# Earlier operand preparation for the second feed-forward's seven-product down-projection, with one more of its residuals moved to accumulating DMA

A Trainium2 kernel in Tile, reviewed for correctness before it was run.

## The reference

~~~python
import math
import jax, jax.numpy as jnp
from jax import lax
import numpy as np
D_MODEL = 1024
BATCH = 1
SEQ = 512
DEPTH = 1
CHUNK = 64
N_HEADS = 16
N_KV_HEADS = 4
HEAD_DIM = 64
WINDOW = 128
WINDOW_CHUNKS = WINDOW // CHUNK
N_BUCKETS = 32
MAX_DISTANCE = 128
LRU_WIDTH = D_MODEL
LRU_BLOCKS = 16
LRU_BLOCK = LRU_WIDTH // LRU_BLOCKS
CONV_WIDTH = 4
LRU_C = 8.0
D_FF = 2816
RMS_EPS = 1e-6
Q_W = N_HEADS * HEAD_DIM
KV_W = N_KV_HEADS * HEAD_DIM
IN_W = Q_W + 2 * KV_W + 2 * LRU_WIDTH
N_BRANCHES = 2
NEG_INF = -1e30
kernel_name = "hybrid_rglru_swa_sink_macaron"
def rms_norm(x, g):
    xf = x.astype(jnp.float32)
    y = xf * lax.rsqrt(jnp.mean(xf * xf, axis=-1, keepdims=True) + RMS_EPS)
    return (y * g.astype(jnp.float32)).astype(x.dtype)
def swiglu(x, w1, w3, w2):
    return (jax.nn.silu(x @ w1) * (x @ w3)) @ w2
def t5_bucket(rel):
    nb = N_BUCKETS // 2
    max_exact = nb // 2
    ret = jnp.where(rel > 0, nb, 0)
    n = jnp.abs(rel)
    nf = jnp.maximum(n, 1).astype(jnp.float32)
    large = max_exact + (jnp.log(nf / max_exact) / math.log(MAX_DISTANCE / max_exact)
                         * (nb - max_exact)).astype(jnp.int32)
    large = jnp.minimum(large, nb - 1)
    return ret + jnp.where(n < max_exact, n, large)
def band_rel_bias(table):
    kb = (WINDOW_CHUNKS + 1) * CHUNK
    i = jnp.arange(CHUNK)[:, None]
    j = jnp.arange(kb)[None, :]
    buckets = t5_bucket(j - WINDOW_CHUNKS * CHUNK - i)
    return jnp.transpose(table[buckets], (2, 0, 1))
def causal_conv(x, w, b):
    s = x.shape[1]
    xp = jnp.pad(x, ((0, 0), (CONV_WIDTH - 1, 0), (0, 0)))
    y = b
    for tap in range(CONV_WIDTH):
        y = y + xp[:, tap:tap + s] * w[tap]
    return y
def rg_lru(x, wa, ba, wx, bx, lam):
    b, s, _ = x.shape
    xf = x.astype(jnp.float32)
    xb = xf.reshape(b, s, LRU_BLOCKS, LRU_BLOCK)
    r = jax.nn.sigmoid(jnp.einsum('bshi,hij->bshj', xb, wa.astype(jnp.float32)).reshape(b, s, LRU_WIDTH) + ba)
    ig = jax.nn.sigmoid(jnp.einsum('bshi,hij->bshj', xb, wx.astype(jnp.float32)).reshape(b, s, LRU_WIDTH) + bx)
    log_a = -LRU_C * r * jax.nn.softplus(-lam.astype(jnp.float32))
    a = jnp.exp(log_a)
    u = jnp.sqrt(-jnp.expm1(2.0 * log_a)) * (ig * xf)
    def combine(c1, c2):
        a1, b1 = c1
        a2, b2 = c2
        return a1 * a2, a2 * b1 + b2
    _, h = lax.associative_scan(combine, (a, u), axis=1)
    return h.astype(x.dtype)
def swa_sink_attention(q, k, v, sinks, bias):
    b, s, _ = q.shape
    nc = s // CHUNK
    kb = (WINDOW_CHUNKS + 1) * CHUNK
    rep = N_HEADS // N_KV_HEADS
    qc = q.reshape(b, nc, CHUNK, N_KV_HEADS, rep, HEAD_DIM)
    pad = ((0, 0), (WINDOW_CHUNKS * CHUNK, 0), (0, 0))
    kp = jnp.pad(k, pad).reshape(b, nc + WINDOW_CHUNKS, CHUNK, N_KV_HEADS, HEAD_DIM)
    vp = jnp.pad(v, pad).reshape(b, nc + WINDOW_CHUNKS, CHUNK, N_KV_HEADS, HEAD_DIM)
    kband = jnp.concatenate([kp[:, w:w + nc] for w in range(WINDOW_CHUNKS + 1)], axis=2)
    vband = jnp.concatenate([vp[:, w:w + nc] for w in range(WINDOW_CHUNKS + 1)], axis=2)
    sc = jnp.einsum('bnqgrd,bnkgd->bngrqk', qc, kband).astype(jnp.float32) * (HEAD_DIM ** -0.5)
    sc = sc + bias.astype(jnp.float32).reshape(N_KV_HEADS, rep, CHUNK, kb)
    key_chunk = jnp.arange(nc)[:, None] - WINDOW_CHUNKS + jnp.arange(kb)[None, :] // CHUNK
    valid = key_chunk >= 0
    sc = jnp.where(valid[None, :, None, None, None, :], sc, NEG_INF)
    sink = jnp.broadcast_to(sinks.astype(jnp.float32).reshape(1, 1, N_KV_HEADS, rep, 1, 1),
                            sc.shape[:-1] + (1,))
    p = jax.nn.softmax(jnp.concatenate([sc, sink], axis=-1), axis=-1)[..., :-1]
    o = jnp.einsum('bngrqk,bnkgd->bnqgrd', p.astype(vband.dtype), vband)
    return o.reshape(b, s, Q_W)
def setup_inputs(seed: int = 0) -> dict:
    key = jax.random.key(seed)
    ks = jax.random.split(key, 32)
    f32 = jnp.float32
    L, D = DEPTH, D_MODEL
    def nrm(k, shape, scale):
        return jax.random.normal(k, shape, f32) * scale
    def gain(k):
        return 1.0 + 0.05 * jax.random.normal(k, (L, D), f32)
    a0 = jax.random.uniform(ks[10], (L, LRU_WIDTH), f32, 0.9, 0.999)
    return {
        "x": jax.random.normal(ks[0], (BATCH, SEQ, D), f32),
        "ffn1_pre_g": gain(ks[1]),
        "ffn1_w1": nrm(ks[2], (L, D, D_FF), D ** -0.5),
        "ffn1_w3": nrm(ks[3], (L, D, D_FF), D ** -0.5),
        "ffn1_w2": nrm(ks[4], (L, D_FF, D), D_FF ** -0.5),
        "ffn1_post_g": gain(ks[5]),
        "mix_pre_g": gain(ks[6]),
        "w_in": nrm(ks[7], (L, D, IN_W), D ** -0.5),
        "conv_w": nrm(ks[8], (L, CONV_WIDTH, LRU_WIDTH), CONV_WIDTH ** -0.5),
        "conv_b": nrm(ks[9], (L, LRU_WIDTH), 0.02),
        "rg_a_w": nrm(ks[11], (L, LRU_BLOCKS, LRU_BLOCK, LRU_BLOCK), LRU_BLOCK ** -0.5),
        "rg_a_b": nrm(ks[12], (L, LRU_WIDTH), 0.1),
        "rg_x_w": nrm(ks[13], (L, LRU_BLOCKS, LRU_BLOCK, LRU_BLOCK), LRU_BLOCK ** -0.5),
        "rg_x_b": nrm(ks[14], (L, LRU_WIDTH), 0.1),
        "lru_lambda": jnp.log(a0) - jnp.log1p(-a0),
        "w_lru_out": nrm(ks[15], (L, LRU_WIDTH, D), LRU_WIDTH ** -0.5),
        "attn_sinks": nrm(ks[16], (L, N_HEADS), 0.5),
        "rel_bias": nrm(ks[17], (N_BUCKETS, N_HEADS), 0.5),
        "w_attn_out": nrm(ks[18], (L, Q_W, D), Q_W ** -0.5),
        "w_gate": nrm(ks[19], (L, D, N_BRANCHES * D), D ** -0.5),
        "b_gate": nrm(ks[20], (L, N_BRANCHES * D), 0.1),
        "w_o": nrm(ks[21], (L, D, D), D ** -0.5),
        "mix_post_g": gain(ks[22]),
        "ffn2_pre_g": gain(ks[23]),
        "ffn2_w1": nrm(ks[24], (L, D, D_FF), D ** -0.5),
        "ffn2_w3": nrm(ks[25], (L, D, D_FF), D ** -0.5),
        "ffn2_w2": nrm(ks[26], (L, D_FF, D), D_FF ** -0.5),
        "ffn2_post_g": gain(ks[27]),
    }
def reference(x, ffn1_pre_g, ffn1_w1, ffn1_w3, ffn1_w2, ffn1_post_g, mix_pre_g, w_in, conv_w, conv_b,
              rg_a_w, rg_a_b, rg_x_w, rg_x_b, lru_lambda, w_lru_out, attn_sinks, rel_bias, w_attn_out,
              w_gate, b_gate, w_o, mix_post_g, ffn2_pre_g, ffn2_w1, ffn2_w3, ffn2_w2, ffn2_post_g):
    b, s, d = x.shape
    bias = band_rel_bias(rel_bias)
    splits = [Q_W, Q_W + KV_W, Q_W + 2 * KV_W, Q_W + 2 * KV_W + LRU_WIDTH]
    h = x
    for l in range(DEPTH):
        f = swiglu(rms_norm(h, ffn1_pre_g[l]), ffn1_w1[l], ffn1_w3[l], ffn1_w2[l])
        h = h + 0.5 * rms_norm(f, ffn1_post_g[l])
        u = rms_norm(h, mix_pre_g[l])
        q, k, v, xr, xg = jnp.split(u @ w_in[l], splits, axis=-1)
        xr = causal_conv(xr, conv_w[l], conv_b[l])
        hr = rg_lru(xr, rg_a_w[l], rg_a_b[l], rg_x_w[l], rg_x_b[l], lru_lambda[l])
        y_a = (hr * jax.nn.gelu(xg)) @ w_lru_out[l]
        y_b = swa_sink_attention(q, k, v, attn_sinks[l], bias) @ w_attn_out[l]
        g = jax.nn.sigmoid(u @ w_gate[l] + b_gate[l]).reshape(b, s, N_BRANCHES, d)
        merged = g[:, :, 0] * y_a + g[:, :, 1] * y_b
        h = h + rms_norm(merged @ w_o[l], mix_post_g[l])
        f = swiglu(rms_norm(h, ffn2_pre_g[l]), ffn2_w1[l], ffn2_w3[l], ffn2_w2[l])
        h = h + 0.5 * rms_norm(f, ffn2_post_g[l])
    return h
_drawn_inputs = setup_inputs
def setup_inputs(seed=0):
    import zlib
    import numpy as np
    out = dict(_drawn_inputs(seed))
    spreads = {}
    factors = {'rg_a_b': 3.773, 'attn_sinks': 8.0, 'ffn2_post_g': 3.935}
    for name, (base, spread) in spreads.items():
        noise = np.random.default_rng([zlib.crc32(name.encode()), seed]).standard_normal(out[name].shape)
        drawn = base * np.exp(spread * noise) if base else spread * noise
        out[name] = __import__('jax').numpy.asarray(drawn.astype(out[name].dtype))
    for name, factor in factors.items():
        out[name] = (out[name] * factor).astype(out[name].dtype)
    return out
~~~

## The kernel before

This version passed the check below.

Parts that the change does not touch are left out, as marked.

~~~python
from contextlib import ExitStack
import numpy as np
import concourse.bass as bass
import concourse.tile as tile
from concourse import mybir
from concourse._compat import with_exitstack
from concourse.masks import make_identity
F32 = mybir.dt.float32
F32R = mybir.dt.float32r
AF = mybir.ActivationFunctionType
ALU = mybir.AluOpType
P = 128
SEQ = 512
D = 1024
KT = D // P
D_FF = 2816
FT = D_FF // P
NT = SEQ // P
N_HEADS = 16
N_KV = 4
HD = 64
N_BUCKETS = 32
EPS = 1e-6
NEG = -1e30
NREL = 383
# ... lines 26 to 40 left out
def hybrid_layer(ctx: ExitStack, tc: tile.TileContext, a: dict, out: bass.AP):
    nc = tc.nc
    act, dve, pool, pe, sp = nc.scalar, nc.vector, nc.gpsimd, nc.tensor, nc.sync
    cp = ctx.enter_context(tc.tile_pool(name="cp", bufs=1))
    sm = ctx.enter_context(tc.tile_pool(name="sm", bufs=4))
    sb = ctx.enter_context(tc.tile_pool(name="sb", bufs=NSLOT))
    pp = ctx.enter_context(tc.tile_pool(name="pp", bufs=8, space=bass.MemoryType.PSUM))
    uid = [0]
    def slot(shape, dt=F32, name="s"):
        uid[0] += 1
        return sb.tile(shape, dt, tag="slot", name=f"{name}_{uid[0]}")
    def bank(name="ps"):
        uid[0] += 1
        return pp.tile([P, 512], F32, tag="ps", name=f"{name}_{uid[0]}")
    def small(w, name="m", bufs=4):
        uid[0] += 1
        return sm.tile([P, w], F32, tag=f"sm{w}", name=f"{name}_{uid[0]}", bufs={1: 11, 4: 12}.get(w, bufs))
    def f32(ap):
        return ap.bitcast(F32)
    ident = cp.tile([P, P], F32, name="ident")
    vec = cp.tile([P, V_N], F32, name="vec")
    chalf = cp.tile([P, KT], F32, name="chalf")
    cneg = cp.tile([P, KT], F32, name="cneg")
    bhalf = cp.tile([P, 4 * KT + 8], F32, name="bhalf")
    bxh = cp.tile([P, 2, KT], F32, name="bxh")
    veps = cp.tile([P, NT], F32, name="veps")
    cp.tile([P, 168], F32, name="gap")
    sm.tile([P, 240], F32, name="gap2", bufs=1)
    uT = cp.tile([P, 2, KT, SEQ], F32R, name="uT")
# ... lines 70 to 124 left out
    def split_to(n):
        while st["split"] < min(n, len(order)) and st["split"] not in paired:
# ... lines 127 to 141 left out
            st["split"] += 1
    def get(nm, i, ahead=2, rawahead=3):
        k = st["get"]
        assert order[k] == (nm, i), (order[k], nm, i)
# ... lines 146 to 155 left out
    def point(flush=False):
        now[0] += 1
        while True:
            first = min((d[0] for d in due), default=None)
            if first is None or (first > now[0] and not flush):
                return
            item = min(d for d in due if d[0] == first) if flush else min((d for d in due if d[0] <= now[0]), key=lambda d: d[1:])
# ... lines 163 to 167 left out
    def mm_feat(ps, w, c0=0, c1=SEQ, xh=None, xl=None, ks=range(KT)):
        wh, wl = w
        for k in ks:
            s = slice(k * P, (k + 1) * P)
            h_ = uT[:, 0, k, c0:c1] if xh is None else xh[k][:, c0:c1]
            l_ = uT[:, 1, k, c0:c1] if xl is None else xl[k][:, c0:c1]
            pe.matmul(ps[:, c0:c1], wh[:, s], h_, start=k == 0 and c0 == 0, stop=False, skip_group_check=True)
            pe.matmul(ps[:, c0:c1], wl[:, s], h_, start=False, stop=False, skip_group_check=True)
            pe.matmul(ps[:, c0:c1], wh[:, s], l_, start=False, stop=k == KT - 1, skip_group_check=True)
            if c1 - c0 == SEQ and k % 4 == 3:
                point()
    def unit(nm, i, **kw):
        w = get(nm, i)
        ps = bank("f")
        mm_feat(ps, w, **kw)
        return ps
# ... lines 184 to 191 left out
    NEWT = -0.5 * D**0.5
# ... lines 193 to 217 left out
    def post_norm(acc, t, gpost, scale, dst, after=None, last=False, eps=D * EPS, mid=None, part=None, ns=(0, 1)):
# ... lines 219 to 223 left out
        for j, n in enumerate(ns):
            c, x, o = cs[n], acc[n], part and part[n]
            if o is not None:
                dve.tensor_tensor(out=o, in0=x, in1=o, op=ALU.add)
                x = o
# ... lines 229 to 262 left out
    def transpose_mm(hg):
        banks = []
        for half in range(2):
            ps = bank("tr")
            for k in range(4):
                kk = half * 4 + k
# ... lines 269 to 287 left out
    def tok_gemm(nm, xs, n, R, gpost_name, scale, gpre_name, first, x_to=None, xf=None, spill=False, then=None, eps=None, pre=None):
        F = n - R
        acc = {}
        w = {}
        def accs(t):
            if t not in acc:
                acc[t] = [bank("acc"), bank("acc")]
            return acc[t]
        x_to = x_to or (lambda k: None)
        if pre:
            pre.run()
            acc.update(pre.accs)
        else:
            both = min(2, F)
            for k in range(both):
                x_to(k + 1)
                w[k] = get(nm, k, ahead=both - k + 1)
            for tt in ((0, 1), (2, 3)):
                for k in range(both):
                    for t in tt:
                        mm_tok(accs(t), xs[k], t, w[k], k == 0, False)
                        if t % 2:
                            point()
            for k in range(both, F):
                x_to(k + 2)
                w[k] = get(nm, k, ahead=2 + (R - 2) * (k + 1) // F)
                for t in range(NT):
                    mm_tok(accs(t), xs[k], t, w[k], k == 0, False)
                    if t % 2:
                        point()
        point(True)
        tail = list(pre.hid.seq) if pre else list(range(F, n))
        for i, k in enumerate(tail):
            x_to(F + i + 1)
            w[k] = get(nm, k, ahead=max(0, len(tail) - 1 - i), rawahead=2)
        gpost = bcast(gpost_name)
        gpre = bcast(gpre_name) if gpre_name else None
        if gpre_name:
            pool.tensor_scalar(out=gpre, in0=gpre, scalar1=NEWT, scalar2=None, op0=ALU.mult)
        us, trs = {}, {}
        ep = lambda t: D * EPS if eps is None else eps[:, t : t + 1]
        split_to(st["get"] + len(first))
        dma_to(st["split"] + 2)
        for t in range(NT):
            for n_ in range(2):
                for k in tail:
                    new = k == tail[0] and (t > 1 and n_ == 1 if pre else k == 0)
                    mm_tok(accs(t), xs[k], t, w[k], new, k == tail[-1], (n_,), bool(pre))
            if not gpre_name:
                o = slot([P, D], name="o")
                def store(nn, c, t=t, o=o):
                    sp.dma_start(out=out[t * P : (t + 1) * P, c], in_=o[:, c])
                post_norm(acc[t], t, gpost, scale * NEWT, o, store, t == NT - 1, part=pre and pre.part(t))
                continue
            if t == NT - 1:
# ... lines 343 to 345 left out
            if t == NT - 2:
                transpose_out(trs[t - 1], t - 1)
            us[t] = norms(acc[t], t, gpost, scale, gpre, spill, ep(t), part=pre and pre.part(t))
            if t == 1:
                transpose_out(trs[t - 1], t - 1, xf)
        if not gpre_name:
            return
        t = NT - 1
        ws, bs = [], []
        def start(ks=range(KT)):
            i = len(bs)
            ws.append(get(*first[i], ahead=len(first) - 1 - i, rawahead=2))
            bs.append(bank("f"))
            if i < len(first) - 1:
                mm_feat(bs[i], ws[i], 0, 256, ks=ks)
        def between():
# ... lines 362 to 365 left out
        mm_feat(bs[0], ws[0], 0, 256, ks=range(3, KT))
        us[t] = norms(acc[t], t, gpost, scale, gpre, spill, ep(t), between, pre and pre.part(t))
        transpose_out(trs[t - 1], t - 1, parts=(1,))
        transpose_xf(trs[t - 2], t - 2, xf, (1,))
# ... lines 370 to 390 left out
    def silu_mul(ps1, ps3, t=None, out=None):
        t = t or slot([P, 2, SEQ], name="sw")
        act.activation(t[:, 0, :], ps1, AF.Silu)
        out = t[:, 1, :] if out is None else out
        dve.tensor_tensor(out=out, in0=ps3, in1=t[:, 0, :], op=ALU.mult)
        return out
    class Hidden:
        def __init__(self, seq):
            self.seq, self.f, self.t, self.done, self.eo = seq, {}, {}, 0, {}
        def place(self, f, own=None):
            if f in self.seq:
                return own
            g = f // 4
            if g not in self.eo:
                self.eo[g] = [slot([P, 2, SEQ], name="hEO") for _ in range(2)]
            return self.eo[g][f % 2][:, f // 2 % 2, :]
        def to(self, n):
            while self.done < min(n, len(self.seq)) and self.seq[self.done] in self.f:
                k = self.seq[self.done]
                hT = slot([P, 2, SEQ], F32R, name="hT")
                split2(hT[:, 0, :], hT[:, 1, :], self.f.pop(k))
                self.t[k] = hT
                self.done += 1
        def __getitem__(self, k):
            return self.t[k]
    class Halves:
        OPERANDS = {"m1": ("b11", 0, 0), "m2": ("b21", 1, 0), "m5": ("b12", 0, 1), "m6": ("b22", 0, 0), "m7": ("b11", 0, 1),
                    "m3": ("b22", 1, 0), "m4": ("b21", 1, 1)}
        BANK = {"m1": "bu", "m6": "bu", "m7": "bu", "m4": "bu", "m5": "bx", "m3": "bx", "m2": "bc"}
        def __init__(self, nm, hid, hooks, gs, names):
            self.nm, self.hid, self.hooks, self.gs, self.names = nm, hid, hooks, gs, names
            self.G = G = len(gs)
            self.loads = [(b, i) for bs in (("b11", "b12"), ("b22", "b21")) for i in range(G) for b in bs]
            if G > 4:
                self.loads[2 * G :] = [(b, i) for b in ("b22", "b21") for i in range(G)]
            self.cast_at = names.index("m3") * G - 5
            self.raw, self.ops, self.loaded, self.ready = {}, {}, 0, 0
            self.bank, self.c, self.accs, self.cast = {}, {}, {}, {}
        def src(self, b, i):
            src = a[self.nm]
            row = (4 * self.gs[i] + int(b[1]) - 1) * P
            return bass.AP(tensor=src.tensor, offset=src.offset + row * D + 512 * (int(b[2]) - 1), ap=[[D, P], [2 * P * D, 2], [1, 512]])
        def load(self, n):
            while self.loaded < min(n, len(self.loads)):
                b, i = self.loads[self.loaded]
                self.raw[b, i] = slot([P, 2, 512], name=f"raw_{self.nm}")
                sp.dma_start(out=self.raw[b, i], in_=self.src(b, i))
                self.loaded += 1
        def x(self, i, odd, half):
            return self.hid.eo[self.gs[i]][odd][:, :, half * 256 : half * 256 + 256]
        def T(self, o, p, q, i):
            dve.tensor_tensor(out=self.raw[o, i], in0=self.raw[p, i], in1=self.raw[q, i], op=ALU.subtract)
        def S(self, o, p, q, i, op=ALU.subtract):
            dve.tensor_tensor(out=self.x(i, *o), in0=self.x(i, *p), in1=self.x(i, *q), op=op)
        def t2(self, i):
            self.T("b22", "b22", "b12", i)
            del self.raw["b12", i]
        def sums(self, m, i):
            if m == "m1":
                self.T("b12", "b12", "b11", i)
                self.S((0, 1), (0, 1), (1, 1), i, ALU.add)
            elif m == "m5":
                if i < T2_EARLY:
                    self.t2(i)
                self.S((0, 0), (0, 1), (0, 0), i)
            elif m == "m2":
                if i >= T2_EARLY:
                    self.t2(i)
                self.T("b11", "b22", "b11", i)
                self.S((1, 0), (1, 0), (0, 0), i)
            elif m == "m6":
                self.S((0, 1), (1, 1), (0, 0), i)
                if self.G > 4:
                    self.T("b21", "b21", "b22", i)
                    del self.raw["b22", i]
            elif m == "m7":
                if self.G == 4:
                    self.T("b21", "b21", "b22", i)
                    del self.raw["b22", i]
                del self.raw["b11", i]
            elif m == "m4":
                del self.raw["b21", i]
        def prep(self, n):
            G = self.G
            while self.ready < min(n, 7 * G):
                u = self.ready
                self.ready += 1
                m, i = self.names[u // G], u % G
                self.load(min(4 * G, 2 * G + 1 + u))
                b, odd, half = self.OPERANDS[m]
                again = m == "m3" and G > 4
                hi = self.cast.pop(i) if m == "m3" and not again else slot([P, 2, 512], F32R, name="whi")
                lo = slot([P, 2, 512], F32R, name="wlo")
                if u < U_SLOTS:
                    xs = slot([P, 2, 2, 256], F32R, name="hx")
                else:
                    xs = uT[:, :, (u + 1) % 8, :].rearrange("p e (j c) -> p e j c", j=2)
                if again:
                    split2(hi, lo, self.cast.pop(i))
                elif m == "m3":
                    act.activation(lo, f32(hi), AF.Copy, scale=-1.0)
                    pool.dma_start(out=lo, in_=self.src(b, i), accum_op=ALU.add)
                else:
                    src = self.raw[b, i]
                    act.activation(hi, src, AF.Copy)
                    if m == "m2":
                        act.activation(lo, src, AF.Copy, scale=-1.0)
                        pool.dma_start(out=lo, in_=self.src(b, i), accum_op=ALU.add)
                    elif m == "m6" and i >= self.G - M6_DMA * (G > 4):
                        act.activation(lo, f32(hi), AF.Copy, scale=-1.0)
                        pool.dma_start(out=lo, in_=src, accum_op=ALU.add)
                    else:
                        dve.tensor_tensor(out=lo, in0=src, in1=f32(hi), op=ALU.subtract)
                split2(xs[:, 0, :, :], xs[:, 1, :, :], self.x(i, odd, half))
                self.ops[u] = hi, lo, xs
                if self.cast_at <= u < self.cast_at + G:
                    n = u - self.cast_at
                    if G > 4:
                        self.cast[n] = slot([P, 2, 512], name=f"raw_{self.nm}")
                        sp.dma_start(out=self.cast[n], in_=self.src("b22", n))
                    else:
                        self.cast[n] = slot([P, 2, 512], F32R, name="whi")
                        pool.dma_start(out=self.cast[n], in_=self.src("b22", n))
                self.sums(m, i)
        def unit(self, u, ts=(0, 1)):
            m, i = self.names[u // self.G], u % self.G
            key = self.BANK[m]
            start = key not in self.bank
            if start:
                self.bank[key] = [bank("hw") for _ in range(2)]
            hi, lo, xs = self.ops[u]
            if ts[-1] == 1:
                del self.ops[u]
            for j in range(2):
                for t in ts:
                    ps, c = self.bank[key][t], slice(t * P, (t + 1) * P)
                    pe.matmul(ps, xs[:, 0, j, c], hi[:, j, :], start=start and j == 0, stop=False, skip_group_check=True)
                    pe.matmul(ps, xs[:, 0, j, c], lo[:, j, :], start=False, stop=False, skip_group_check=True)
                    pe.matmul(ps, xs[:, 1, j, c], hi[:, j, :], start=False, stop=i == self.G - 1, skip_group_check=True)
        def out(self, m):
            k, b = {"m1": ("q1", "bu"), "m5": ("q5", "bx"), "m6": ("u", "bu"), "m7": ("q5", "bu")}[m]
            if m != "m7":
                self.c[k] = slot([P, 2, 512], name="hc")
            for t, ps in enumerate(self.bank[b]):
                o = self.c[k][:, t, :]
                if m == "m7":
# ... lines 537 to 540 left out
            if t < 2:
                return [self.c["q1"][:, t, :], self.c["u"][:, t, :]]
            return [None, self.c["q5"][:, t - 2, :]]
        def step(self, u, ts=(0, 1)):
            self.prep(u + LEAD)
            for fn in self.hooks.get(u, ()):
                fn()
            self.unit(u, ts)
            m = self.names[u // self.G]
            if u % self.G == self.G - 1 and m in ("m1", "m5", "m6", "m7"):
                later(0, lambda: self.out(m), 0)
            point()
        def run(self):
            for u in range(7 * self.G):
                self.step(u)
            self.hid.eo.clear()
            for t in range(NT):
                n0 = self.bank["bc" if t < 2 else "bu"][t % 2]
                self.accs[t] = [n0, self.bank["bx"][t] if t < 2 else bank("acc")]
            self.bank.clear()
    def blocks(nm, hid, pairs, late, h_src, gs, names, marks):
        hooks = {u: [] for u in range(7 * len(gs))}
        def tail_tile(n):
            hid.to(n + 1)
            split_to(st["get"] + n + 1)
        def h_back(t):
            h[t] = slot([P, D], name="h")
            sp.dma_start(out=h[t], in_=h_src(t))
        for at_, fn in zip(marks, (lambda n: dma_to(st["get"] + n + 1), tail_tile, h_back)):
            for n, u in enumerate(at_):
                hooks[u].append(lambda n=n, fn=fn: fn(n))
        half = Halves(nm, hid, hooks, gs, names)
        pairs.more = lambda n: half.load(LOAD_PAIRS[n])
        ahead = lambda: half.prep(half.ready + 1)
        end = len(pairs.jobs) - 1
        late[end, 1], late[end, 2 if pairs.R is None else 3] = [ahead], [ahead]
        pairs.run(ahead, late)
        return half
    def last_gemm(nm, hid, half, gpost_name, scale):
        tail, G, w = list(hid.seq), half.G, {}
        gpost = []
        half.hooks[GPOST_AT].append(lambda: gpost.append(bcast(gpost_name)))
        for u in range(5 * G):
            half.step(u)
        for i, k in enumerate(tail):
            w[k] = get(nm, k, ahead=len(tail) - 1 - i, rawahead=0)
        acc = {t: [half.bank["bc"][t], half.bank["bx"][t]] for t in range(2)}
        def classical(t, n, new=False):
            for k in tail:
                mm_tok(acc[t], hid[k], t, w[k], new and k == tail[0], k == tail[-1], (n,), True)
        def norm(t, ns, last=False):
            o = slot([P, D], name="o")
            def store(nn, c):
                sp.dma_start(out=out[t * P : (t + 1) * P, c], in_=o[:, c])
            post_norm(acc[t], t, gpost[0], scale * NEWT, o, store, last, part=half.part(t), ns=ns)
        for t in range(2):
            for n in range(2):
                classical(t, n)
            half.prep(5 * G + LEAD + 1 + t)
            norm(t, (0, 1))
        for u in range(5 * G, 6 * G):
            half.step(u)
        for t in range(2, 4):
            acc[t] = [half.bank["bu"][t - 2], bank("acc")]
            classical(t, 1, True)
        for t in range(2, 4):
            for u in range(6 * G, 7 * G):
                half.step(u, (t - 2,))
            classical(t, 0)
            norm(t, (1, 0), t == 3)
    QH = 4 * P
    def mm_s(wa, x, ps, more=False, mark=True):
        wh, wl = wa
        for k in range(4):
            s = slice(k * P, (k + 1) * P)
            xh, xl = x(0, k), x(1, k)
            first = k == 0 and not more
            pe.matmul(ps, wh[:, s], xh, start=first, stop=False, skip_group_check=True)
            pe.matmul(ps, wl[:, s], xh, start=False, stop=False, skip_group_check=True)
# ... lines 620 to 622 left out
    class Pairs:
        def __init__(self, names, f0, f1, X, hid=None, R=None):
# ... lines 625 to 627 left out
            self.k0 = order.index((self.na, f0))
            self.w, self.c1, self.ready = {}, {}, set()
        def raws(self, m):
            k, more = self.k0 + 2 * len(self.jobs), max(0, m + 1 - len(self.jobs))
            dma_to(min(self.k0 + 2 * m + 2, k) + (0 if self.more else more))
            if self.more and more:
                self.more(more)
        def prep(self, m, i, eng=None):
            if m >= len(self.jobs) or (m, i) in self.ready:
                return
            self.ready.add((m, i))
            k = self.k0 + 2 * m
            if i == 0:
                if k not in loaded or k + 1 not in loaded:
                    self.raws(m)
                s12, s34 = slot([P, 2 * QH], name="S12"), slot([P, 2 * QH], name="S34")
                self.w[m] = {"r": (raws.pop(k), raws.pop(k + 1)), "s": (s12, s34)}
            W = self.w[m]
# ... lines 646 to 658 left out
            if i == 0:
                e = eng or pool
                e.tensor_tensor(out=s12[:, :QH], in0=a21, in1=a22, op=ALU.add)
                e.tensor_tensor(out=s12[:, QH:], in0=s12[:, :QH], in1=a11, op=ALU.subtract)
                if self.R is None:
                    sums34(e)
            elif i == 1:
                halves(both(ra), "a11", "a12")
            elif i == 2:
                if self.R is not None:
                    sums34(dve)
                halves(both(s12), "s1", "s2")
            elif i == 3:
                halves(both(s34), "s3", "s4")
            elif i == 4:
                t = slot([P, 2, QH], F32R, name="w22")
                split2(t[:, 0, :], t[:, 1, :], a22)
# ... lines 676 to 678 left out
        def run(self, tail, hooks={}):
            X = self.X
            assert st["get"] == st["split"] == self.k0, (st, self.k0)
            st["get"] = st["split"] = self.k0 + 2 * len(self.jobs)
            last = silu = lambda: None
            for n, (nm, f) in enumerate(self.jobs):
                W = self.w.pop(n)
# ... lines 686 to 689 left out
                if first:
                    self.c1[f] = c
                bu, bx, bc = (bank("c")[:, :256] for _ in range(3))
                at = lambda i: [f() for f in hooks.get((n, i), ())]
                mm_s(W["a11"], X["b11"], bu)
                act.activation(q1, bu, AF.Copy)
                at(1)
                mm_s(W["s1"], X["t1"], bx)
                act.activation(q5, bx, AF.Copy)
                at(2)
                if self.R is not None:
                    self.prep(n + 1, 1)
                silu = last() or silu
                self.prep(n + 1, 1)
                mm_s(W["s2"], X["t2"], bu, True)
                del W["s1"], W["s2"]
                act.activation(u, bu, AF.Copy)
                at(3)
                if n == len(self.jobs) - 1:
                    silu()
                    silu = lambda: None
                    if self.R is None:
                        tail()
                self.prep(n + 1, 2)
                def c11():
                    mm_s(W["a12"], X["b21"], bc)
                    del W["a11"], W["a12"]
                    dve.tensor_tensor(out=c[:, 0, :256], in0=bc, in1=q1, op=ALU.add)
                if n < len(self.jobs) - 1:
                    c11()
                mm_s(W["s4"], X["b22"], bx, True)
# ... lines 721 to 727 left out
                dve.tensor_tensor(out=c[:, 1, 256:], in0=v, in1=q5, op=ALU.add)
                if n == len(self.jobs) - 1:
                    tail()
                    if self.R is not None:
                        tail()
                    c11()
                if not first:
                    c1 = self.c1[f]
                    to = self.hid.f
# ... lines 737 to 742 left out
                def last(W=W, bu=bu, c=c, f=f, first=first):
                    mm_s(W.pop("a22"), X["t4"], bu, True)
                    if first and self.R is not None:
                        act.activation(c[:, 1, :256], bu, AF.Copy)
                        dve.tensor_tensor(out=c, in0=c, in1=self.R, op=ALU.mult)
# ... lines 748 to 756 left out
    class GeluPairs(Pairs):
        def run(self, scans, yh, yl, tail, between):
            X, end = self.X, len(self.jobs) - 1
            assert st["get"] == st["split"] == self.k0, (st, self.k0)
            st["get"] = st["split"] = self.k0 + 2 * len(self.jobs)
            self.raws(2)
            last = mult = parts = lambda: None
            gelu = lambda v: act.activation(v, v, AF.Gelu_apprx_tanh)
            for n, (nm, f) in enumerate(self.jobs):
                W = self.w.pop(n)
                tmp = slot([P, 4, 256], name="ct")
                q1, q5, u, v = (tmp[:, i, :] for i in range(4))
                c = slot([P, 2, SEQ], name="cc")
                bu, bx, bc = (bank("c")[:, :256] for _ in range(3))
                mm_s(W["a11"], X["b11"], bu)
                act.activation(q1, bu, AF.Copy)
                mm_s(W["s1"], X["t1"], bx)
                act.activation(q5, bx, AF.Copy)
                self.prep(n + 1, 1)
# ... lines 776 to 781 left out
                def c11():
                    mm_s(W["a12"], X["b21"], bc)
                    dve.tensor_tensor(out=c[:, 0, :256], in0=bc, in1=q1, op=ALU.add)
                if n < end:
                    c11()
                mm_s(W["s4"], X["b22"], bx, True)
                dve.tensor_tensor(out=c[:, 0, 256:], in0=bx, in1=u, op=ALU.add)
                parts()
                self.prep(n + 1, 3)
                if n == end:
                    tail()
                mm_s(W["s3"], X["t3"], bu, True)
                act.activation(v, bu, AF.Copy)
                dve.tensor_tensor(out=c[:, 1, 256:], in0=v, in1=q5, op=ALU.add)
                if n == end:
                    c11()
                gelu(c[:, 0, :])
                if n < end:
                    self.prep(n + 1, 4)
                    self.prep(n + 2, 0)
# ... lines 802 to 816 left out
    class GatePairs(Pairs):
        def run(self, gz, bias, tail):
            X, end = self.X, len(self.jobs) - 1
            assert st["get"] == st["split"] == self.k0, (st, self.k0)
            st["get"] = st["split"] = self.k0 + 2 * len(self.jobs)
            last = lambda: None
            for n, (nm, f) in enumerate(self.jobs):
                W = self.w[n]
                tmp = slot([P, 4, 256], name="ct")
                q1, q5, u, v = (tmp[:, i, :] for i in range(4))
                c = gz[f // 2] = slot([P, 2, SEQ], name="g")
                bu, bx, bc = (bank("c")[:, :256] for _ in range(3))
                def gate(ps, i, c0, c1, c=c, f=f):
                    act.activation(c[:, i, c0:c1], ps, AF.Tanh, scale=0.5, bias=bias(f + i))
                mm_s(W["a11"], X["b11"], bu)
                act.activation(q1, bu, AF.Copy)
                mm_s(W["s1"], X["t1"], bx, mark=False)
                act.activation(q5, bx, AF.Copy)
                self.prep(n + 1, 1)
                last()
                def c11():
                    mm_s(W["a12"], X["b21"], bc, mark=False)
                    del W["a11"], W["a12"]
                    dve.tensor_tensor(out=c[:, 0, :256], in0=bc, in1=q1, op=ALU.add)
                if n < end:
                    c11()
                mm_s(W["s2"], X["t2"], bu, True)
                del W["s1"], W["s2"]
                act.activation(u, bu, AF.Copy)
                self.prep(n + 1, 2)
# ... lines 847 to 868 left out
    NS = 3
# ... lines 870 to 946 left out
    tiny_r = [sm.tile([P, NT], F32R, tag="smr", name=f"rn{n}", bufs=2) for n in range(2)]
# ... lines 948 to 1030 left out
    def to_uT(src, hh, th):
        v = [uT[:, e, 4 * hh : 4 * hh + 4, th * 256 : th * 256 + 256] for e in range(2)]
        split2(v[0], v[1], src)
        return uview(hh, th)
    def single(nm, i, ahead):
        w = get(nm, i, ahead=ahead)
        ps.append(bank("f"))
# ... lines 1038 to 1060 left out
    P_ = pairs_a.prep
# ... lines 1062 to 1217 left out
    KS = {}
# ... lines 1219 to 1237 left out
    for t in range(NT):
        ps = bank("v")
        c = slice(t * P, (t + 1) * P)
        o = ps[:, :256]
# ... lines 1242 to 1249 left out
    QS = {}
# ... lines 1251 to 1262 left out
    point(True)
    spills = {1: ("t1", "t2"), 2: ("t3", "t4")}
    pairs_g.run(scans, yh, yl, lambda: split_to(st["split"] + 1), lambda n: [t_spill(key) for key in spills.get(n, ())])
    X3 = pairs_g = None
# ... lines 1267 to 1277 left out
    def att_s(g, j):
# ... lines 1279 to 1285 left out
        for hp in range(2):
            ps = bank("s")
            for hh in range(2):
                x = 2 * hp + hh
# ... lines 1290 to 1315 left out
    def att_t(g, j):
        pt = at.pop((g, j))
        kts = (0, 1) if j else (1,)
        PH = slot([P, 2, 512], F32R, name="PH")
        PL = slot([P, 2, 512], F32R, name="PL")
        pss = [bank("pt") for _ in kts]
        for ps, kt in zip(pss, kts):
            for x in range(4):
# ... lines 1324 to 1329 left out
    def att_o(g, j, PH, PL, kts):
        if j == 0:
            OH[g] = slot([P, 2, SEQ], F32R, name="OH")
            OL[g] = slot([P, 2, SEQ], F32R, name="OL")
        ps = bank("o")
        for kt in kts:
            tk = j - 1 + kt
# ... lines 1337 to 1357 left out
    def emit_step(n):
        g, j = steps[n]
        if j == 0 and g + 1 < N_KV:
            bias_load(g + 1)
        att_s(g, j)
    w_first = get(*att_units[0])
    point(True)
    bias_load(0)
    X4 = {"b11": uview(0, 0), "b21": uview(1, 0), "b22": uview(1, 1)}
    pairs_m = GatePairs(("wg",), WGP, 16, X4)
    for i, p in GP_AT:
# ... lines 1369 to 1371 left out
    for n, p in enumerate(TB_AT):
        later(p, lambda n=n: t_back(f"t{n + 1}"), 3)
    for n in range(len(steps)):
        later(1 + int(n * ATT_STEP) + (n >= 4), lambda n=n: emit_step(n))
    for nm, i in att_units:
        w = w_first or get(nm, i)
        w_first = None
        ps = bank("f")
        if nm == "lru":
            mm_feat(ps, w, xh=[yh[k // 2][:, k % 2, :] for k in range(KT)], xl=[yl[k // 2][:, k % 2, :] for k in range(KT)])
# ... lines 1382 to 1403 left out
    hid, tn = Hidden(TAIL_B), []
    X2 = {"b11": uview(0, 0), "b21": uview(1, 0), "b22": uview(1, 1)}
    pairs_b = Pairs(("w1b", "w3b"), NC2, FT, X2, hid)
    dma_one(pairs_b.k0)
# ... lines 1408 to 1410 left out
    for i in range(8):
        if i:
            w = get("wao", i)
        ps = bank("f")
        mm_feat(ps, w, xh=xh, xl=xl)
        later(1, lambda i=i, ps=ps: mg_out(i, ps))
# ... lines 1417 to 1419 left out
    def operands():
# ... lines 1421 to 1423 left out
        dve.tensor_tensor(out=t[0], in0=xf[0, 1], in1=xf[0, 0], op=ALU.subtract)
        X2["t1"] = to_slots(t[0])
        dve.tensor_tensor(out=t[1], in0=xf[1, 1], in1=t[0], op=ALU.subtract)
        X2["t2"] = to_slots(t[1])
# ... lines 1428 to 1437 left out
    del bs
    late = {(0, 1): [lambda: X2.update(t4=to_uT(tn[3], 0, 1)), tn.clear]}
    pairs_b.prep(1, 1)
    half = blocks("w2b", hid, pairs_b, late, lambda t: h_scr[t], GS_B, NAMES_B, MARKS_B)
    X2 = pairs_b = None
    last_gemm("w2b", hid, half, "ffn2_post_g", 0.5)
CONV_AT = (0, 1, 2, 4, 5, 6, 8, 10)
RG_AT = (3, 5, 7, 9, 11, 13, 15, 17)
WARM = 18
ATT_STEP = 2.2
ATT_LAG = (1, 1, 4, 1, 3, 1)
RG_LAG = 2
DECAY_AT = (9, 10, 13, 14, 17, 18, 21, 22)
SCAN_AT = (23,) * 8
SCAN_LAG = (1, 2, 3, 4, 5, 6, 7, 8)
T_AT = (3, 4, 5, 6), (4, 5, 6, 7)
RAW_AT = (18, 27)
PREP_AT = (22, 27, 29, 31, 33)
PREP_1 = 30
NSLOT = 42
WGP = 14
GP_AT = ((0, 36), (1, 38), (2, 39), (3, 40), (4, 42))
GRAW_AT = (29, 30)
TB_AT = (34, 35, 36, 37)
BY_DMA = {("wg", i) for i in range(2)}
BY_POOL = {("wg", i) for i in range(2, 8)} | {("wk", 0), ("wk", 1)}
TAIL_A = (0, 1, 20, 21, 2, 3)
KEPT_AT = (18, 19), (21, 22), (22, 23)
LEAD = 5
U_SLOTS = 4
LOAD_PAIRS = (0, 4, 6, 8)
GS_A = (1, 2, 3, 4)
NAMES_A = ("m1", "m5", "m2", "m6", "m7", "m3", "m4")
MARKS_A = (14, 16, 18, 20, 22, 24), (16, 18, 20, 22, 24, 26), (24, 25, 26, 27)
TAIL_B = (20, 21)
GS_B = (0, 1, 2, 3, 4)
NAMES_B = ("m1", "m5", "m2", "m6", "m3", "m7", "m4")
MARKS_B = (17, 18), (20, 22), (21, 22, 27, 29)
GPOST_AT = 22
T2_EARLY = 3
M6_DMA = 3
RO = 6
NC1 = 4
NG = 2
NC2 = 2
def _cols(w):
    k, f = w.shape
    return np.ascontiguousarray(w.reshape(k // P, P, f // P, P).transpose(2, 1, 0, 3)).reshape(-1, k)
def _chan(v):
    return v.reshape(-1, P).T
def kernel(**inputs):
    import concourse.bacc as _bacc
    from concourse.bass_utils import run_bass_kernel_spmd as _run
    i = {k: np.asarray(v) for k, v in inputs.items()}
    x = i["x"].reshape(SEQ, D)
    w_in = i["w_in"][0]
    wv = w_in[:, 1280:1536].reshape(2, 4, P, 256).transpose(0, 2, 1, 3).reshape(2 * P, D)
    vec = np.concatenate(
        [
            _chan(i["conv_w"][0]), _chan(i["conv_b"][0]), _chan(i["rg_a_b"][0]), _chan(i["rg_x_b"][0]),
            _chan(i["lru_lambda"][0]), _chan(i["b_gate"][0]), _chan(i["ffn1_pre_g"][0]),
            np.broadcast_to(i["attn_sinks"][0], (P, N_HEADS)),
        ],
        axis=1,
    )
    host = {
        "x": x, "xT": x.T, "vec": vec, "onehot": _onehot(), "rel_bias": i["rel_bias"],
        "w1a": _cols(i["ffn1_w1"][0]), "w3a": _cols(i["ffn1_w3"][0]), "w2a": i["ffn1_w2"][0],
        "wq": _cols(w_in[:, :1024]), "wk": _cols(w_in[:, 1024:1280]), "wv": wv,
        "xr": _cols(w_in[:, 1536:2560]), "xg": _cols(w_in[:, 2560:]),
        "rg_a_w": i["rg_a_w"][0], "rg_x_w": i["rg_x_w"][0],
        "lru": _cols(i["w_lru_out"][0]), "wao": _cols(i["w_attn_out"][0]), "wg": _cols(i["w_gate"][0]),
        "wo": i["w_o"][0],
        "w1b": _cols(i["ffn2_w1"][0]), "w3b": _cols(i["ffn2_w3"][0]), "w2b": i["ffn2_w2"][0],
        "ffn1_post_g": i["ffn1_post_g"][0], "mix_pre_g": i["mix_pre_g"][0], "mix_post_g": i["mix_post_g"][0],
        "ffn2_pre_g": i["ffn2_pre_g"][0], "ffn2_post_g": i["ffn2_post_g"][0],
    }
    nc = _bacc.Bacc("TRN2", target_bir_lowering=False, num_devices=1)
    arrays, aps = {}, {}
    for name, v in host.items():
        v = np.ascontiguousarray(v)
        arrays[f"in_{name}_dram"] = v
        aps[name] = nc.dram_tensor(f"in_{name}_dram", v.shape, mybir.dt.from_np(v.dtype), kind="ExternalInput").ap()
    out = nc.dram_tensor("out_0_dram", (SEQ, D), F32, kind="ExternalOutput").ap()
# ... lines 1522 to 1527 left out
~~~

## The change

The change pulls preparation of the blocked w2b GEMM forward into the last four jobs of the w1b/w3b pair loop. The first four raw weight tiles load earlier, and the first sums of weights and activations (`t1`, `s1`) are issued once from there, with a set so that `sums` does not repeat them. One more unit is prepared ahead, at `late[end - 1, 2]`. The low-part residual of m4 moves from the Vector engine to an accumulating DMA, in place of the m6 cases chosen by `M6_DMA`.

~~~diff
--- before.py
+++ after.py
@@ -424,9 +424,9 @@
             if G > 4:
                 self.loads[2 * G :] = [(b, i) for b in ("b22", "b21") for i in range(G)]
             self.cast_at = names.index("m3") * G - 5
             self.raw, self.ops, self.loaded, self.ready = {}, {}, 0, 0
-            self.bank, self.c, self.accs, self.cast = {}, {}, {}, {}
+            self.bank, self.c, self.accs, self.cast, self.did = {}, {}, {}, {}, set()
         def src(self, b, i):
             src = a[self.nm]
             row = (4 * self.gs[i] + int(b[1]) - 1) * P
             return bass.AP(tensor=src.tensor, offset=src.offset + row * D + 512 * (int(b[2]) - 1), ap=[[D, P], [2 * P * D, 2], [1, 512]])
@@ -444,12 +444,20 @@
             dve.tensor_tensor(out=self.x(i, *o), in0=self.x(i, *p), in1=self.x(i, *q), op=op)
         def t2(self, i):
             self.T("b22", "b22", "b12", i)
             del self.raw["b12", i]
+        def t1(self, i):
+            if ("t", i) not in self.did:
+                self.did.add(("t", i))
+                self.T("b12", "b12", "b11", i)
+        def s1(self, i):
+            if ("s", i) not in self.did:
+                self.did.add(("s", i))
+                self.S((0, 1), (0, 1), (1, 1), i, ALU.add)
         def sums(self, m, i):
             if m == "m1":
-                self.T("b12", "b12", "b11", i)
-                self.S((0, 1), (0, 1), (1, 1), i, ALU.add)
+                self.t1(i)
+                self.s1(i)
             elif m == "m5":
                 if i < T2_EARLY:
                     self.t2(i)
                 self.S((0, 0), (0, 1), (0, 0), i)
@@ -495,9 +503,9 @@
                     act.activation(hi, src, AF.Copy)
                     if m == "m2":
                         act.activation(lo, src, AF.Copy, scale=-1.0)
                         pool.dma_start(out=lo, in_=self.src(b, i), accum_op=ALU.add)
-                    elif m == "m6" and i >= self.G - M6_DMA * (G > 4):
+                    elif m == "m4" and G > 4:
                         act.activation(lo, f32(hi), AF.Copy, scale=-1.0)
                         pool.dma_start(out=lo, in_=src, accum_op=ALU.add)
                     else:
                         dve.tensor_tensor(out=lo, in0=src, in1=f32(hi), op=ALU.subtract)
@@ -573,8 +581,13 @@
         pairs.more = lambda n: half.load(LOAD_PAIRS[n])
         ahead = lambda: half.prep(half.ready + 1)
         end = len(pairs.jobs) - 1
         late[end, 1], late[end, 2 if pairs.R is None else 3] = [ahead], [ahead]
+        if pairs.R is None:
+            late[end - 3, 1] = [lambda: half.load(4)]
+            late[end - 2, 1] = [lambda i=i: half.s1(i) for i in range(len(gs) - 1)] + [lambda: half.t1(0)]
+            late[end - 1, 1] = [lambda: half.t1(1)]
+            late[end - 1, 2] = [ahead]
         pairs.run(ahead, late)
         return half
     def last_gemm(nm, hid, half, gpost_name, scale):
         tail, G, w = list(hid.seq), half.G, {}
@@ -1474,9 +1487,8 @@
 NAMES_B = ("m1", "m5", "m2", "m6", "m3", "m7", "m4")
 MARKS_B = (17, 18), (20, 22), (21, 22, 27, 29)
 GPOST_AT = 22
 T2_EARLY = 3
-M6_DMA = 3
 RO = 6
 NC1 = 4
 NG = 2
 NC2 = 2
~~~

## The check

The check is the build for the chip, then a run in the instruction-level simulator with its race detector on. The run must end, and the outputs must be finite and agree with the reference within bounds. The ways it can end:

A. it passes
B. a data race: two accesses to the same memory (SBUF, PSUM or DRAM) that nothing orders, a PSUM bank conflict among them
C. a semaphore race: a wait that different increments can meet, or an increment or clear that is not ordered with a wait and can change what the wait sees
D. deadlock or hang: instructions wait on each other for ever, whether the build finds the cycle, the simulator stops, or the run times out
E. NaN or inf turns up in an output or on the way
F. wrong values: finite, but they differ from the reference by more than the check allows
G. a read of memory that was never written or still holds another tile's data, or an access out of bounds
H. the build refuses the kernel: no space, an operand or instruction that the hardware rules do not allow, or a check of the builder such as low-precision accumulation
I. the chip stops the program with an error

## The review, before the run

The order of work in the last job of `Pairs.run`, and what an extra `ahead` writes there, carry the most risk.

**Count of `ahead` calls for pairs_b.** `pairs_b` is built without R, so `R is None`.
- Before the change there were four calls: `(end, 1)`, `(end, 2)`, the `tail()` under `if self.R is None`, and the `tail()` after `c[:, 1, 256:]`. They prepared u = 0..3.
- `late[end - 1, 2] = [ahead]` adds a fifth, so the final `tail()` now prepares u = 4.
- pairs_a still makes four.

**Where unit 4 puts its activations.** `if u < U_SLOTS` with `U_SLOTS = 4` gives u = 0..3 a slot. Unit 4 takes `uT[:, :, (u + 1) % 8, :]`, which is `uT[:, :, 5, :]`, both hi and lo, all 512 columns. Before, u = 4 was first prepared in `step(0)`, after the pair loop had ended.

**Who still reads uT then.** `X2["b21"]` is `uview(1, 0)`. By `to_uT`, that is blocks 4..7, columns 0..255. In the last job the code runs `tail()` and only then `c11()`, which does `mm_s(W["a12"], X["b21"], bc)`.
- In program order the split for u = 4 overwrites block 5 before c11 reads it.
- Tile follows program order, so the matmul waits for that write and reads the new data. Nothing is unordered, so the race detector has nothing to report.
- c11's k = 1 term multiplies by hidden values of f = 16 (group 4, odd 0, j = 0, tokens 0..255) instead of block 5 of the normalised input.
- The s4 product reads `b22` before that `tail()`, and t4 is in blocks 0..3, so both survive.

**Size of the error.** c11 forms `c[:, 0, :256]` of (w3b, 20): 128 hidden features over 256 tokens, with one of eight contraction blocks replaced. That is roughly a 0.4 relative error on 128 of 2816 features, or about 8–9% of the feed-forward output for those tokens. `post_norm` does not remove it, and the gain is scaled by 3.935 and then halved. The output error is of order 0.1, far above the accuracy of a three-product hi/lo split.

**Hoisted s1.** It touches groups 0..3, that is f ≤ 15. With two jobs per feature pair, job `end - 2` is (w3b, 18), so f = 14, 15 were finished jobs earlier. Group 4 is left to `sums`. Unit m1 reads only half 0, while `s1` changes half 1 of the even tile. Safe.

**Hoisted t1.** `half.load(4)` brings b11 and b12 for i = 0, 1 before `t1(0)` and `t1(1)`. m1 casts b11, which `t1` only reads. The `did` set stops a second subtraction. Safe.

**m4 by DMA.** `b21` already holds b21 − b22 from the m6 sums when G > 4. lo is first `-hi`, then the pool DMA adds the raw tile, the form m6 used before. Tile orders the activation, the accumulate and the matmul. `del self.raw[...]` drops only the Python reference. Safe.

**Slots.** The 42 slots are tight. At `(end - 1, 2)`, load(11) plus hi, lo and xs can push the program-order count to about 46. The already prepared matmuls of that job and the previous `last` need no new slot and can free enough. At u = 4, 15 raw, 10 hi/lo, 4 xs and 10 eo make 39, and the remaining pair tiles can drain. A stall is likely; a cycle is not evident, though left-out lines prevent an exact count.

**PSUM.** The hoisted work opens no banks and changes no start flags.

**Initialisation and finiteness.** The wrong block holds written, finite hidden data, so neither NaN nor a stale-tile read follows.

Least trusted place: the second `tail()` before `c11()`, with `U_SLOTS` still 4.

A 5%, B 2%, C 1%, D 5%, E 1%, F 83%, G 1%, H 2%, I 0%

Forecast: F

## The result

The version deadlocked.

~~~text
DeadlockException: Deadlock detected!
Tile raw_w2b_1974_10762 (needed by I-10763, InstDMACopy from kernel.py::437) is waiting for a slot of tag 'slot' of pool 'sb' (bufs=42); all of that tag's slots are held by cc_1936_10514, cc_1958_10648, ct_1957_10647, hEO_1629_8259, hEO_1630_8260, hEO_1696_8745, hEO_1697_8746, hEO_1762_9243, hEO_1763_9244, hEO_1828_9741, hEO_1829_9742, hEO_1894_10239, hEO_1895_10240, hx_1949_10561, hx_1965_10669, hx_1969_10691, hx_1973_10729, raw_w2b_1906_10274, raw_w2b_1907_10276, raw_w2b_1908_10278, raw_w2b_1909_10280, raw_w2b_1940_10545, raw_w2b_1941_10547, raw_w2b_1942_10549, raw_w2b_1943_10551, raw_w2b_19 [cut]
If the tiles on a line above must be live at the same time, raise bufs= for their tag or give some of them another tag.
  line 1534, in kernel: with tile.TileContext(nc) as tc:
~~~

## The repair

A later version passed the same check. Against the failing version:

~~~diff
--- before.py
+++ after.py
@@ -472,25 +472,26 @@
                     self.T("b21", "b21", "b22", i)
                     del self.raw["b22", i]
             elif m == "m7":
                 if self.G == 4:
                     self.T("b21", "b21", "b22", i)
                     del self.raw["b22", i]
                 del self.raw["b11", i]
             elif m == "m4":
                 del self.raw["b21", i]
-        def prep(self, n):
+        def prep(self, n, load=True):
             G = self.G
             while self.ready < min(n, 7 * G):
                 u = self.ready
                 self.ready += 1
                 m, i = self.names[u // G], u % G
-                self.load(min(4 * G, 2 * G + 1 + u))
+                if load:
+                    self.load(min(4 * G, 2 * G + 1 + u))
                 b, odd, half = self.OPERANDS[m]
                 again = m == "m3" and G > 4
                 hi = self.cast.pop(i) if m == "m3" and not again else slot([P, 2, 512], F32R, name="whi")
                 lo = slot([P, 2, 512], F32R, name="wlo")
                 if u < U_SLOTS:
                     xs = slot([P, 2, 2, 256], F32R, name="hx")
                 else:
                     xs = uT[:, :, (u + 1) % 8, :].rearrange("p e (j c) -> p e j c", j=2)
                 if again:
@@ -573,26 +574,26 @@
             split_to(st["get"] + n + 1)
         def h_back(t):
             h[t] = slot([P, D], name="h")
             sp.dma_start(out=h[t], in_=h_src(t))
         for at_, fn in zip(marks, (lambda n: dma_to(st["get"] + n + 1), tail_tile, h_back)):
             for n, u in enumerate(at_):
                 hooks[u].append(lambda n=n, fn=fn: fn(n))
         half = Halves(nm, hid, hooks, gs, names)
         pairs.more = lambda n: half.load(LOAD_PAIRS[n])
-        ahead = lambda: half.prep(half.ready + 1)
+        ahead = lambda: half.prep(min(half.ready + 1, U_SLOTS))
         end = len(pairs.jobs) - 1
         late[end, 1], late[end, 2 if pairs.R is None else 3] = [ahead], [ahead]
         if pairs.R is None:
             late[end - 3, 1] = [lambda: half.load(4)]
             late[end - 2, 1] = [lambda i=i: half.s1(i) for i in range(len(gs) - 1)] + [lambda: half.t1(0)]
             late[end - 1, 1] = [lambda: half.t1(1)]
-            late[end - 1, 2] = [ahead]
+            late[end - 1, 2] = [lambda: half.prep(1, False)]
         pairs.run(ahead, late)
         return half
     def last_gemm(nm, hid, half, gpost_name, scale):
         tail, G, w = list(hid.seq), half.G, {}
         gpost = []
         half.hooks[GPOST_AT].append(lambda: gpost.append(bcast(gpost_name)))
         for u in range(5 * G):
             half.step(u)
         for i, k in enumerate(tail):
~~~

## Which parts matter

Each of these was run through the same check:

- only the part of the repair at lines 481 to 481 (from `def prep(self, n):`) of the failing version: deadlocked, as before
- only the part of the repair at lines 582 to 582 (from `ahead = lambda: half.prep(half.ready + 1)`) of the failing version: passed the check

## Why

**Fault.** The new line `late[end - 1, 2] = [ahead]` adds a fifth call of `ahead = lambda: half.prep(half.ready + 1)` to pairs_b. There were four before: `(end, 1)`, `(end, 2)` and two `tail()` calls. The last `tail()` now prepares u = 4 inside the last pair job, ahead of `c11()` and of `last`. Before the change, u = 4 was first prepared in `step(0)`, after the pair loop.

**Which request waits.** Line 437 is the `sp.dma_start` in `load`. `slot` and `bank` share one counter, so the numbers can be counted:
- Job end − 1 has cc_1936 and three banks, 1937–1939.
- u = 0 calls `self.load(min(4 * G, 2 * G + 1 + u))`, which is load(11). Only four raws were loaded, so it takes seven: 1940–1946. Then come hi, lo and hx_1949.
- Job end has ct_1957, cc_1958 and banks 1959–1961.
- u = 1, 2 and 3 each take raw, hi, lo and hx, ending at hx_1965, hx_1969 and hx_1973.
- The next number, 1974, is the first tile of u = 4. It is the 15th raw, from load(15).

**What holds the 42 slots.** 14 raws, 8 hi/lo tiles, 4 hx and 10 hEO make 36. With cc_1936, cc_1958 and ct_1957 that is 39. The other three names fall in the cut text. Job end's weight tiles fit: seven numbers, 1950–1956, are two for a11/a12, two for s1/s2, two for s3/s4 and one w22. Only a12 and w22 have uses left. If a11 and a12 share one hi tile and one lo tile, that makes three tiles; the lines that allocate them are left out, so this is inferred.

**Code order.** The waiter, raw_w2b_1974, is coded in the second `tail()`. The uses that would free the holders are coded after it:
- `c11()` reads a12 and q1 (in ct_1957) and writes cc_1958.
- `last` uses w22, and the multiplies by `c1` need cc_1936.
- The units and `sums` that end the life of hx, hi/lo, raw and hEO come later still.

So the load waits for slots that only later code gives back.

**A second tie in the same call.** With `U_SLOTS = 4`, u = 4 puts its activations in `uT[:, :, 5, :]`. `X2["b21"]` is blocks 4..7, columns 0..255, and `c11()` reads it afterwards. That makes c11 depend on u = 4's split.

**Repair.** `ahead = lambda: half.prep(min(half.ready + 1, U_SLOTS))` makes the fifth call do nothing. u = 4 returns to `step(0)` through `self.prep(u + LEAD)`, behind `c11()` and `last`. This line alone passed the check. It is a cure: the request is moved behind the releases, and uT is left intact for c11. Nothing is hidden from the checker.

The parameter `load=True` alone deadlocked as before, as it must with its default. `if load:` and `late[end - 1, 2] = [lambda: half.prep(1, False)]` delay the burst of seven loads. They are not needed, since the one-line repair passed without them. The hoisted `t1` and `s1` and the m4 accumulating DMA also stayed in that passing version.

**Not settled.** The printed code does not show why later work that looks ready, such as `last` or unit 0, could not run first and free a slot. Engine order and the uT tie to c11 are both candidates, and the cap removes both together. Whether more slots alone would build is not run. The wrong values that the uT overwrite would give are not run either.

## On a chip

The build stops on the slot cycle, so no program reaches a chip and the deadlock itself can do no harm there. By the code, if slots had sufficed, the early write of uT block 5 would have given `c11()` hidden data in place of its operand, hence wrong numbers on a chip too; this is not run.

## The review in hindsight

The review found the right call: the fifth `ahead`, in the `tail()` that comes before `c11()`, with `U_SLOTS` still 4. It then chose F, giving D 5%.

The step that went wrong is "15 raw, 10 hi/lo, 4 xs and 10 eo make 39, and the remaining pair tiles can drain". That draining was assumed and not traced. The review had itself placed `c11()` after this `tail()`. `c11()` still needs a12, q1 in the job's ct tile and the job's cc tile; `last` still needs w22, and the multiplies by `c1` need the first cc tile. That is at least five tiles, and 39 + 5 exceeds `NSLOT = 42`. The count should also have been taken at the first request of u = 4, the raw load, with every holder's last use marked as before or after it.

Its own words "A stall is likely" pointed there. Its uT overwrite is sound by the code, and the cap at `U_SLOTS` removes it, but a deadlock found at build comes before any value is computed.

## What to carry to other kernels

When preparation is moved earlier in a kernel with one shared slot tag, count the live tiles at the new request and mark for each holder whether its last use is coded before or after that request. If the pool is full and every holder's last use comes later, suspect a build deadlock. Count how often a "prepare one more" closure is called after a hook is added, and cap it where its storage changes kind. When one misplaced call threatens both slots and values, the slot fault shows first, because it is found when the kernel is built.
